# A change to a kernel

A Trainium2 kernel in Tile. Each change is traced through the code before it is run; then its result is given, and at the end why.

## The inputs

From the reference program:

~~~python
D_MODEL = 1024
BATCH = 1
SEQ = 256
DEPTH = 1
N_MEM = 256
EPS = 1e-6
NEG = -1e30
A_HEADS = 16
A_HEAD_DIM = 64
A_WIDTH = A_HEADS * A_HEAD_DIM
MOBA_BLOCK = 256
MOBA_TOPK = 3
MOBA_Q_CHUNK = 32
ROPE_THETA = 10000.0
B_HEADS = 8
B_KEY_DIM = 128
B_VAL_DIM = D_MODEL // B_HEADS
B_KEY_WIDTH = B_HEADS * B_KEY_DIM
B_VAL_WIDTH = B_HEADS * B_VAL_DIM
HGRN_CHUNK = 64
X_HEADS = 4
X_HEAD_DIM = D_MODEL // X_HEADS
FFN_HIDDEN = ((8 * D_MODEL + 3 * 256 - 1) // (3 * 256)) * 256
IN_WIDTHS = (A_WIDTH, A_WIDTH, A_WIDTH, B_KEY_WIDTH, B_KEY_WIDTH, B_VAL_WIDTH, B_VAL_WIDTH, D_MODEL, D_MODEL)
IN_WIDTH = A_WIDTH * 3 + B_KEY_WIDTH * 2 + B_VAL_WIDTH * 2 + D_MODEL * 2
kernel_name = "hybrid_moba_hgrn2_griffin_merge"
_drawn_inputs = setup_inputs
def setup_inputs(seed: int = 0) -> dict:
    key = jax.random.key(seed)
    ks = jax.random.split(key, 24)
    f32 = jnp.float32
    def w(k, shape, fan_in):
        return jax.random.normal(k, shape, f32) * (fan_in ** -0.5)
    def gain(k, shape):
        return 1.0 + 0.02 * jax.random.normal(k, shape, f32)
    x = jax.random.normal(ks[0], (BATCH, SEQ, D_MODEL), f32)
    mem = jax.random.normal(ks[1], (BATCH, N_MEM, D_MODEL), f32)
    offs = jax.random.randint(ks[2], (BATCH, 1), 0, 1024, dtype=jnp.int32)
    positions = offs + jnp.arange(SEQ, dtype=jnp.int32)[None, :]
    return {
        "x": x,
        "mem": mem,
        "positions": positions,
        "norm_mix_g": gain(ks[3], (DEPTH, D_MODEL)),
        "w_in": w(ks[4], (DEPTH, D_MODEL, IN_WIDTH), D_MODEL),
        "hgrn_lb_logits": 0.5 * jax.random.normal(ks[5], (DEPTH + 1, B_KEY_WIDTH), f32),
        "hgrn_norm_g": gain(ks[6], (DEPTH, B_VAL_WIDTH)),
        "w_br_attn": w(ks[7], (DEPTH, A_WIDTH, D_MODEL), A_WIDTH),
        "w_br_hgrn": w(ks[8], (DEPTH, B_VAL_WIDTH, D_MODEL), B_VAL_WIDTH),
        "w_out": w(ks[9], (DEPTH, D_MODEL, D_MODEL), D_MODEL),
        "norm_x_g": gain(ks[10], (DEPTH, D_MODEL)),
        "norm_mem_g": gain(ks[11], (DEPTH, D_MODEL)),
        "wq_x": w(ks[12], (DEPTH, D_MODEL, D_MODEL), D_MODEL),
        "wkv_x": w(ks[13], (DEPTH, D_MODEL, 2 * D_MODEL), D_MODEL),
        "wo_x": w(ks[14], (DEPTH, D_MODEL, D_MODEL), D_MODEL),
        "norm_ffn_g": gain(ks[15], (DEPTH, D_MODEL)),
        "w_ffn_in": w(ks[16], (DEPTH, D_MODEL, 2 * FFN_HIDDEN), D_MODEL),
        "w_ffn_out": w(ks[17], (DEPTH, FFN_HIDDEN, D_MODEL), FFN_HIDDEN),
        "final_norm_g": gain(ks[18], (D_MODEL,)),
    }
def setup_inputs(seed=0):
    import zlib
    import numpy as np
    out = dict(_drawn_inputs(seed))
    spreads = {}
    factors = {'norm_mix_g': 5.455,
     'hgrn_lb_logits': 2.782,
     'hgrn_norm_g': 7.919,
     'norm_x_g': 8.0,
     'norm_mem_g': 8.0,
     'norm_ffn_g': 17.293,
     'final_norm_g': 8.442}
    for name, (base, spread) in spreads.items():
        noise = np.random.default_rng([zlib.crc32(name.encode()), seed]).standard_normal(out[name].shape)
        drawn = base * np.exp(spread * noise) if base else spread * noise
        out[name] = __import__('jax').numpy.asarray(drawn.astype(out[name].dtype))
    for name, factor in factors.items():
        out[name] = (out[name] * factor).astype(out[name].dtype)
    return out
~~~

## The kernel

This version passes the check below. Parts that the changes do not touch are left out, as marked.

~~~python
import itertools
from contextlib import ExitStack
import numpy as np
import concourse.bass as bass
import concourse.bacc as bacc
import concourse.tile as tile
from concourse import mybir
from concourse.bass_utils import run_bass_kernel_spmd
F32 = mybir.dt.float32
F32R = mybir.dt.float32r
I32 = mybir.dt.int32
AF = mybir.ActivationFunctionType
ALU = mybir.AluOpType
AX = mybir.AxisListType
PSUM = bass.MemoryType.PSUM
S, D, NK = 256, 1024, 8
AH, HD = 16, 64
BH = 8
XH, XD = 4, 256
FH = 2816
NF = FH // 128
EPS = 1e-6
# ... lines 23 to 29 stand in the diff
TWO_PI = 6.283185307179586
RND = 12582912.0
C_ID, C_MA, C_IF = 0, 128, 512
C_W = 544
V_MIX, V_X, V_MEM, V_FFN, V_HG, V_L0, V_L1 = (8 * i for i in range(7))
def plan():
    order = []
    def tgroup(name, base):
        return [("T", name, base + c * 512, kh) for c in range(2) for kh in range(2)]
    order += [("T", "w_in", 4096 + c * 512, kh) for kh in range(2) for c in range(2)]
    order += [("F", "w_in", 3 * 1024 + c * 256) for c in range(4)]
    for base in (5, 2, 0, 1, 6):
        order += tgroup("w_in", base * 1024)
    order += tgroup("w_in", 8 * 1024) + tgroup("w_in", 7 * 1024)
# ... lines 44 to 76 left out
SPACING = 9
TURNS = {6: (0,), 10: (1,), 12: (2,), 19: (3,), 21: (4,), 28: (5,), 30: (6,), 38: (7,), 41: (8,)}
MIDWAY = {45: (9,)}
def lay(ws):
    out = np.empty((len(ORDER), 128, 2048), np.float32)
    for i, u in enumerate(ORDER):
        if u[0] == "F":
            w = ws[u[1]][:, u[2]:u[2] + 256]
            out[i].reshape(128, 8, 256)[...] = w.reshape(8, 128, 256).transpose(1, 0, 2)
        elif u[0] == "T":
            w = ws[u[1]][u[3] * 512:(u[3] + 1) * 512, u[2]:u[2] + 512]
# ... lines 88 to 93 stand in the diff
            o = out[i].reshape(128, 4, 512)
            for m in range(2):
                w = ws["w_ffn_in"][u[2] * 512:(u[2] + 1) * 512, m * FH + u[1] * 256:m * FH + (u[1] + 1) * 256]
                o[:, :, m * 256:(m + 1) * 256] = w.reshape(4, 128, 256).transpose(1, 0, 2)
        else:
            w = ws["w_ffn_out"][u[1] * 256:(u[1] + 1) * 256]
            out[i].reshape(128, 2, 1024)[...] = w.reshape(2, 128, 1024).transpose(1, 0, 2)
    return out
def constants():
    c = np.zeros((128, C_W), np.float32)
    c[:, C_ID:C_ID + 128] = np.eye(128)
# ... lines 105 to 112 left out
    for i, (L, lo, hi) in enumerate(((1, 0, 1), (2, 0, 2), (4, 2, 4), (4, 0, 2), (8, 0, 8), (16, 8, 16), (16, 0, 8))):
        m[:, i] = (p // (2 * L) == t // L) & (p % (2 * L) >= lo) & (p % (2 * L) < hi)
    return c, m.reshape(128, 448)
# ... lines 116 to 119 left out
def build(tc, A, out):
    nc = tc.nc
    V, SC, G, PE, SY = nc.vector, nc.scalar, nc.gpsimd, nc.tensor, nc.sync
    with ExitStack() as ctx:
        def pool(name, bufs, **k):
            return ctx.enter_context(tc.tile_pool(name=name, bufs=bufs, **k))
        cp = pool("cp", 1)
        wr, wh, wl = pool("wr", 3), pool("wh", 3), pool("wl", 3)
        bp = pool("bp", 1)
        ta, tb, pt = pool("ta", 7), pool("tb", 2), pool("pt", 2)
# ... lines 130 to 133 left out
        def big(tag, name, shape=(128, 8, 256), dt=F32):
            return bp.tile(list(shape), dt, name=name, tag=tag)
        def t2(name, shape=(128, 512)):
            return ta.tile(list(shape), F32, name=name, tag="ta")
        def t2b(name, shape=(128, 512)):
            return tb.tile(list(shape), F32, name=name, tag="tb")
        def small(name, shape):
            return sp.tile([128] + list(shape), F32, name=name)
        def piece(ap, a):
            flat = ap.rearrange("p c -> (p c)")
            return flat[128 * a.start:128 * a.stop].rearrange("(p c) -> p c", p=128)
        def bank(name, shape=(128, 512)):
            return sm.tile(list(shape), F32, name=name, tag="sm")
        cst = cp.tile([128, C_IF], F32, name="cst")
        gv = cp.tile([128, 90], F32, name="gv")
        lm = cp.tile([128, 448], I32, name="lm")
        ifq, posi = gv[:, 56:88], gv[:, 88:90].bitcast(I32)
        nhalf = cp.tile([128, 4], F32, name="nhalf")
        ident = cst[:, C_ID:C_ID + 128]
        H = big("B0", "H", (128, 2, 1024))
        ones = cp.tile([128, 1], F32, name="ones")
        V.memset(nhalf, -0.5)
        V.memset(ones, 1.0)
        ready = {}
        made, at = [0], [0]
        def prep(tags=None, raw=None):
            i = made[0]
            made[0] += 1
            first = i < 2
            if raw is None:
                raw = wr.tile([128, 2048], F32, name="raw", tag="raw")
            if tags is None:
                hi = wh.tile([128, 2048], F32R, name="hi", tag="hi")
                lo = wl.tile([128, 2048], F32R, name="lo", tag="lo")
            else:
                hi = big(tags[0], "hix", (128, 2048), F32R)
                lo = big(tags[1], "lox", (128, 2048), F32R)
# ... lines 171 to 197 stand in the diff
            todo = list(later)
            later.clear()
            for f in todo:
                f()
            for g in list(bg):
                if next(g, 0) == 0:
                    bg.remove(g)
        def start(g):
            bg.append(g)
# ... lines 207 to 221 stand in the diff
            u = t2("ku", (128, 256))
            SC.activation(u, ps[:, 1], AF.Copy)
            V.tensor_tensor(dst, ps[:, 0], u, op=ALU.add)
        def gemm_f(X2, evict):
            w = by_k(nxt(), 8)
            for m in range(2):
                a = slice(m * 128, (m + 1) * 128)
                ps = mm.tile([128, 2, 256], F32, name="psf", tag="mm")
                for k in range(8):
                    PE.matmul(ps, w[0][:, k, a], X2[:, :, k], start=k == 0, stop=False)
# ... lines 232 to 242 stand in the diff
            for kh in range(2):
                w = by_k(nxt(), 4)
                for t in range(2):
                    t_part(pss[t], w, X, t, kh)
                    if between:
                        between.pop(0)()
                    if kh == 1:
                        evict(t, pss[t])
                tick()
        def split(src, hi, lo, scale=None):
            if scale is None:
                SC.activation(hi, src, AF.Copy)
                V.tensor_tensor(lo, src, hi.bitcast(F32), op=ALU.subtract)
            else:
                SC.activation(hi, src, AF.Copy, scale=scale)
                V.scalar_tensor_tensor(lo, src, scale, hi.bitcast(F32), op0=ALU.mult, op1=ALU.subtract)
        def rstd_of(ssq, name, n=2, mult=1.0 / D, eps=EPS):
            v = small("v_", [n])
            V.tensor_scalar(v, ssq, mult, eps, op0=ALU.mult, op1=ALU.add)
            r = cp.tile([128, n], F32, name="r_" + name)
            G.tensor_tensor(r, v, nhalf[:, :n], op=ALU.pow)
            return r
        def rows_of(r, name, tag):
            b = bank("rb")
            for t in range(2):
                PE.transpose(b[:, t * 128:(t + 1) * 128], r[:, t:t + 1].to_broadcast([128, 128]), ident)
            o = cp.tile([128, 256], F32, name="rows_" + name, tag=tag)
            SC.activation(o, b[:, :256], AF.Copy)
            return o
        def square(raw, c):
            a = slice(2 * c, 2 * c + 2)
            SC.activation(raw[:, a], raw[:, a], AF.Square)
            if c % 2 == 1:
                b = slice(2 * c - 2, 2 * c)
                V.tensor_tensor(raw[:, a], raw[:, a], raw[:, b], op=ALU.add)
        def feature_sum(raw):
            V.tensor_tensor(raw[:, 2:4], raw[:, 2:4], raw[:, 6:8], op=ALU.add)
            V.tensor_tensor(raw[:, 2], raw[:, 2], raw[:, 3], op=ALU.add)
        def feature_rstd(raw, name):
            ps = bank("ssq", (128, 2))
            for t in range(2):
                PE.matmul(ps[:, t:t + 1], raw[:, 2, t * 128:(t + 1) * 128], ones, start=True, stop=True)
            return rstd_of(ps, name)
        XX = big("P2", "XX", (128, 2, 8, 256), F32R)
        Xh, Xl = XX[:, 0], XX[:, 1]
        X = (Xh, Xl)
# ... lines 289 to 324 stand in the diff
            posf = small("posf", [2])
            G.tensor_copy(posf, posi)
            q = cp.tile([128, 7, 2, 32], F32, name="rt")
            ang, m, mh, ml, r, t, u = (q[:, i] for i in range(7))
            for i in range(2):
                G.tensor_scalar(ang[:, i], ifq, posf[:, i:i + 1], None, op0=ALU.mult)
            def rnd(o, src, c):
                G.tensor_scalar(o, src, c, None, op0=ALU.mult)
                G.tensor_scalar(o, o, RND, None, op0=ALU.add)
                G.tensor_scalar(o, o, RND, None, op0=ALU.subtract)
# ... lines 335 to 340 left out
            G.tensor_tensor(ml, m, mh, op=ALU.subtract)
            yield 1
            acc(r, mh, -D1, ang)
            acc(r, ml, -D1, r)
            yield 1
# ... lines 346 to 349 left out
            yield 1
# ... lines 351 to 357 left out
            yield 1
# ... lines 359 to 363 left out
            for _ in range(4):
                yield 1
            tc.keep_in_program_order(SC.activation(m, r, AF.Sin))
            tc.keep_in_program_order(SC.activation(mh, t, AF.Sin))
# ... lines 368 to 376 left out
        next(rt)
        next(rt)
        lbt = cp.tile([128, 8], F32, name="lbt")
        oml = cp.tile([128, 8], F32, name="oml")
        l0, l1 = gv[:, V_L0:V_L0 + 8], gv[:, V_L1:V_L1 + 8]
        lx, le = (cp.tile([128, n], F32, name=z) for z, n in (("lx", 8), ("le", 16)))
        V.tensor_tensor(lx, l0, l1, op=ALU.max)
        V.tensor_tensor(le[:, 0:8], l0, lx, op=ALU.subtract)
        V.tensor_tensor(le[:, 8:16], l1, lx, op=ALU.subtract)
        SC.activation(le, le, AF.Exp)
# ... lines 387 to 392 left out
        QP, KS = QK[:, 0], QK[:, 1]
        QQ = big("B6", "QQ", (128, 16, 192))
        gate_a = cp.tile([128, 8], F32, name="gate_a")
        gate_b = cp.tile([128, 8], F32, name="gate_b")
        V.tensor_scalar(gate_a, oml, 0.5, None, op0=ALU.mult)
        V.tensor_tensor(gate_b, lbt, gate_a, op=ALU.add)
        v4 = "p h (a b) -> p (h a) b"
        def turned(th, c, use):
            def turn():
                for b in range(2):
                    bk = bank("fT_", (128, 2, 256))
                    for j in range(2):
                        for t in range(2):
                            PE.transpose(bk[:, j, t * 128:(t + 1) * 128],
# ... lines 407 to 409 left out
        def ev_f(c):
            th = {}
            def use(h0, bk):
                for j in range(2):
                    h = h0 + j
                    dst = fT[:, 2 * h:2 * h + 2].rearrange("p a b -> p (a b)")
                    if j == 0:
                        SC.activation(dst, bk[:, j], AF.Identity, scale=gate_a[:, h:h + 1], bias=gate_b[:, h:h + 1])
# ... lines 418 to 420 left out
                a = slice(2 * h0, 2 * h0 + 4)
                SC.activation(KS[:, a], fT[:, a], AF.Copy, scale=-1.0, bias=1.0)
            def ev(t, ps):
                th[t] = t2("fth")
                SC.activation(th[t], ps, AF.Tanh, scale=r_half[:, t:t + 1])
# ... lines 426 to 428 left out
        def ev_q(c):
            def ev(m, ps):
                a = slice(4 * c + 2 * m, 4 * c + 2 * m + 2)
                u = t2b("qu", (128, 256))
                halves(u, ps)
                V.tensor_tensor(u, u, rows_x, op=ALU.mult)
                q = QQ[:, a, 64:192]
                SC.activation(q, u.rearrange("p (a b) -> p a b", a=2), AF.Silu)
                V.tensor_tensor(QP[:, a], q, fT[:, a], op=ALU.mult)
                odd = QP[:, a].rearrange("p a (b c) -> p a b c", c=2)[:, :, :, 1]
                SC.activation(QQ[:, a, 0:64], odd, AF.Copy)
# ... lines 440 to 466 stand in the diff
            SC.activation(junk[:, t], H[:, t], AF.Square, accum_out=ssqx[:, t:t + 1])
        r_x = rstd_of(ssqx, "x")
        next(rt)
        next(rt)
        r_half = cp.tile([128, 2], F32, name="r_half")
        V.tensor_scalar(r_half, r_x, 0.5, None, op0=ALU.mult)
        ev = ev_f(0)
        for t in range(2):
            ev(t, pss[0][t])
        tick()
        w = by_k(nxt(), 4)
        ev = ev_f(1)
        for t in range(2):
            t_part(pss[1][t], w, X, t, 1)
            ev(t, pss[1][t])
# ... lines 482 to 487 left out
        Tt = big("B14", "Tt", (128, 2048))
# ... lines 489 to 498 left out
        def level_one(g, bs):
            for b in bs:
                a0 = 8 * g + 2 * b
                ps = bank("l1", (128, 2, 192))
                for j in range(2):
                    PE.matmul(ps[:, j], KS[:, a0 + j], QQ[:, a0 + j], start=True, stop=True)
                V.tensor_tensor(at3[:, a0:a0 + 2], ps[:, :, 64:192], bc(ident, 2, 1), op=ALU.mult)
                _, up = blocks(at3[:, a0:a0 + 2], 1)
                V.copy_predicated(up[:, :, :, 0], bc(lm[:, 0:64], 2, 1), ps[:, :, 0:64])
        def widen(g, L, parts="qkt"):
            ga = slice(8 * g, 8 * g + 8)
            T1 = tview(L, g).rearrange("p a (i w) -> p a i w", w=2)
            T0, Tq = T1[:, :, :, 0], T1[:, :, :, 1]
            if L < 64:
                _, qs = blocks(QP[:, ga], L)
                kf, _ = blocks(KS[:, ga], L)
# ... lines 515 to 528 left out
        def pair_queries(g, L):
            ga = slice(8 * g, 8 * g + 8)
            n = 32 // L
            mv = [QQ[:, ga, 64 * i:64 * i + 64] for i in range(3)]
            SC.activation(mv[0].rearrange("p a (i j) -> p a i j", j=L), blocks(QP[:, ga], L)[1], AF.Copy)
            widen(g, L, "qt")
            wide = blocks(QP[:, ga], 2 * L)[1]
            SC.activation(mv[1].rearrange("p a (i j) -> p a i j", j=2 * L), wide, AF.Copy)
# ... lines 537 to 539 left out
        def pair_levels(g, L, bs):
            for b in bs:
                a0 = 8 * g + 2 * b
                ps = bank("lp", (128, 2, 192))
                for j in range(2):
                    PE.matmul(ps[:, j], KS[:, a0 + j], QQ[:, a0 + j], start=True, stop=True)
# ... lines 546 to 551 left out
        def level(g, M):
            ga = slice(8 * g, 8 * g + 8)
            if M == 32:
                ps = bank("lv", (128, 8, 32))
                for j in range(8):
                    for w in range(2):
                        r = slice(64 * w, 64 * w + 32)
                        PE.matmul(ps[r, j], KS[:, 8 * g + j, r],
                                  QP[:, 8 * g + j, 64 * w + 32:64 * w + 64], start=True, stop=True)
                for w in range(2):
                    r = slice(64 * w, 64 * w + 32)
                    V.tensor_copy(at3[r, ga, 64 * w + 32:64 * w + 64], ps[r])
            elif M == 64:
                ps = bank("lv", (128, 8, 64))
                for j in range(8):
                    PE.matmul(ps[0:64, j], KS[:, 8 * g + j, 0:64], QP[:, 8 * g + j, 64:128],
                              start=True, stop=True)
                V.tensor_copy(at3[0:64, ga, 64:128], ps[0:64])
            else:
                ps = bank("lv", (128, 4, 128))
                for j in range(4):
                    PE.matmul(ps[:, j], KS[:, 8 * g + 2 * j], QP[:, 8 * g + 2 * j + 1],
                              start=True, stop=True)
                SC.activation(AT[:, 16 + 4 * g:20 + 4 * g], ps, AF.Copy)
        def hgrn():
            yield 1
            for g in range(2):
                level_one(g, (0, 1))
                yield 1
# ... lines 581 to 583 left out
                yield 1
            for L in (2, 8):
                for g in range(2):
                    pair_levels(g, L, (0, 1))
                    yield 1
# ... lines 589 to 593 left out
                    yield 1
            for M in (32, 64, 128):
                for g in range(2):
# ... lines 597 to 599 left out
                    yield 1
        def hgrn_out(obh, obl):
            for g in range(2):
                for t in range(2):
                    ps = bank("ho", (128, 4, 128))
                    for j in range(4):
                        h = 4 * g + j
                        a = slice(h * 128, (h + 1) * 128)
                        if t == 0:
                            PE.matmul(ps[:, j], AT[:, 2 * h], Vb[:, 0, a], start=True, stop=True)
                        else:
                            PE.matmul(ps[:, j], AT[:, 16 + h], Vb[:, 0, a], start=True, stop=False)
                            PE.matmul(ps[:, j], AT[:, 2 * h + 1], Vb[:, 1, a], start=False, stop=True)
                    on = t2b("hon", (128, 4, 128))
                    SC.activation(on, ps, AF.Copy)
# ... lines 615 to 617 left out
                    V.tensor_reduce(ssq, sq, axis=AX.X, op=ALU.add)
                    V.tensor_scalar(v, ssq, 1.0 / 128.0, 128.0 * EPS, op0=ALU.mult, op1=ALU.add)
                    G.tensor_tensor(r, v, nhalf, op=ALU.pow)
                    a = slice(g * 512, (g + 1) * 512)
# ... lines 622 to 624 left out
                    yield 1
            for b in range(4):
                ps = bank("hT", (128, 2, 256))
                for j in range(2):
                    h = 2 * b + j
                    for t in range(2):
                        PE.transpose(ps[:, j, t * 128:(t + 1) * 128], sog[:, t, h * 128:(h + 1) * 128], ident)
                for j in range(2):
                    h = 2 * b + j
                    split(ps[:, j], obh[:, h], obl[:, h], gv[:, V_HG + h:V_HG + h + 1])
                yield 1
        where = {u: i for i, u in enumerate(ORDER)}
        scr = {}
        def block(q, name):
            i, kh = {"11": (1, 0), "21": (1, 1), "12": (0, 0), "22": (0, 1)}[name]
            return A["w"][where["I", q + i, kh]]
        def block_sums():
            def add(t, q, name):
                tc.keep_in_program_order(G.dma_start(t, block(q, name), accum_op=ALU.add, max_dma_last_dim=8192))
# ... lines 644 to 646 left out
            for g, q in enumerate(DOUBLES):
# ... lines 648 to 650 left out
                at_step(i, lambda t=t3, q=q: tc.keep_in_program_order(SY.dma_start(t, block(q, "22"))))
                at_step(i + 6, lambda t=t1, q=q: tc.keep_in_program_order(SY.dma_start(t, block(q, "11"))))
                at_step(i + 4, lambda t=t3, q=q: add(t, q, "12"))
                at_step(i + 10, lambda t=t1, q=q: add(t, q, "12"))
                at_step(i + 8, lambda t=t2_, t3=t3: tc.keep_in_program_order(SY.dma_start(t, t3)))
                at_step(i + 12, lambda t=t2_, q=q: add(t, q, "11"))
                if g == 0:
                    t4 = dr.tile([128, 2048], F32, name="t4")
                    scr[q]["P4"] = t4
                    at_step(i + 16, lambda t=t4, t2_=t2_: tc.keep_in_program_order(SY.dma_start(t, t2_)))
                    at_step(i + 20, lambda t=t4, q=q: add(t, q, "21"))
            for i in range(max(steps) + 1):
                for f in steps.get(i, ()):
                    f()
                yield 1
# ... lines 666 to 672 left out
        next(hg)
        start(hg)
        def ev_v(dst, c, r):
            def ev(t, ps):
                SC.activation(dst[:, t, c * 512:(c + 1) * 512], ps, AF.Copy, scale=r[:, t:t + 1])
            return ev
        Vb = big("B7", "Vb", (128, 2, 1024))
        for c in range(2):
            gemm_t(X, ev_v(Vb, c, r_x))
        va = big("B4", "va", (128, 2, 1024))
        for c in range(2):
            gemm_t(X, ev_v(va, c, r_x))
        drain(rt)
# ... lines 686 to 708 left out
        def duo(hp):
# ... lines 710 to 715 left out
            for ps in ss:
                p = t2("ap", (128, 384))
                mx, nm, sums = small("amx", [2]), small("anm", [2]), small("asum", [2])
# ... lines 719 to 732 left out
            for p in pr:
                pT = bank("aT", (128, 384))
                for i in range(3):
                    a = slice(i * 128, (i + 1) * 128)
                    PE.transpose(pT[:, a], p[:, a], ident)
                q = pt.tile([128, 384], F32, name="pT", tag="pt")
                SC.activation(q, pT, AF.Copy)
                pts.append(q)
            yield 1
            po = bank("ao", (128, 256))
            for t in range(2):
                for e, (r, q) in enumerate(zip(rows, pts)):
                    h = 2 * hp + e
                    PE.matmul(po[r, t * 128:256], va[:, t, h * 64:(h + 1) * 64], q[:, 256 * t:256 + 128 * t],
                              start=t == 0, stop=t == 1, skip_group_check=True)
            split(po, oah[:, hp], oal[:, hp])
        def attention():
            yield 1
            live = []
            made = 0
            for i in range(AH):
                for g in list(live):
                    if next(g, 0) == 0:
                        live.remove(g)
                if made < AH // 2 and i % 3 != 2:
                    g = duo(made)
                    next(g)
                    live.append(g)
                    made += 1
                yield 1
            assert made == AH // 2 and not live
# ... lines 764 to 767 left out
        def ev_og(c):
            def ev(t, ps):
                th = t2("oth")
                xs = t2b("oxs")
                SC.activation(th, ps, AF.Tanh, scale=r_half[:, t:t + 1])
                SC.activation(xs, ps, AF.Copy, scale=r_half[:, t:t + 1])
# ... lines 774 to 776 left out
        for c in range(2):
            gemm_t(X, ev_og(c))
# ... lines 779 to 782 left out
        tbt = big("B14", "tbt", (128, 2, 1024))
        def ev_g(dst, c):
            def ev(t, ps):
                SC.activation(dst[:, t, c * 512:(c + 1) * 512], ps, AF.Tanh, scale=r_half[:, t:t + 1])
# ... lines 787 to 792 left out
        def ev_ya(c):
            def ev(t, ps):
                a = slice(c * 512, (c + 1) * 512)
# ... lines 796 to 798 left out
                def turn():
                    bk = bank("mT", (128, 4, 128))
                    for j in range(4):
                        PE.transpose(bk[:, j], d[:, j * 128:(j + 1) * 128], ident)
                    ks, ts = slice(4 * c, 4 * c + 4), slice(t * 128, (t + 1) * 128)
# ... lines 804 to 807 left out
        for c in range(2):
            gemm_t(X, ev_g(tbt, c))
        tat = big("B7", "tat", (128, 2, 1024))
        for c in range(2):
            gemm_t(X, ev_g(tat, c))
        drain(ho)
# ... lines 814 to 817 left out
        drain(ag)
        mraw = big("B11", "mraw")
        SY.dma_start(mraw, A["mT"])
        M2 = big("P0", "M2", (128, 2, 8, 256), F32R)
        Mh, Ml = M2[:, 0], M2[:, 1]
        def memory():
            raw = mraw
            yield 1
            yield 1
            for k in range(8):
                split(raw[:, k], Mh[:, k], Ml[:, k], gv[:, V_MEM + k:V_MEM + k + 1])
                if k % 2 == 1:
                    square(raw, k // 2)
                if k in (2, 5, 7):
                    yield 1
            feature_sum(raw)
            yield 1
            mem["r"] = feature_rstd(raw, "m")
            yield 1
# ... lines 837 to 845 left out
        ssq1 = cp.tile([128, 2, 2], F32, name="ssq1")
        ssq2 = cp.tile([128, 2, 2], F32, name="ssq2")
        def add_h(t, c, ps, scale, ssq):
            d = H[:, t, c * 512:(c + 1) * 512]
            if scale is None:
                V.tensor_tensor(d, ps, d, op=ALU.add)
            else:
                V.scalar_tensor_tensor(d, ps, scale, d, op0=ALU.mult, op1=ALU.add)
            j = t2b("hjunk")
# ... lines 855 to 862 left out
        def turn_h1(b):
            ps = bank("h1T", (128, 2, 256))
            for j in range(2):
                for t in range(2):
                    k = 2 * b + j
                    PE.transpose(ps[:, j, t * 128:(t + 1) * 128], H[:, t, k * 128:(k + 1) * 128], ident)
            for j in range(2):
                k = 2 * b + j
                split(ps[:, j], h1h[:, k], h1l[:, k], gv[:, V_X + k:V_X + k + 1])
        def h1_work():
            yield 1
            yield 1
            turn_h1(0)
            turn_h1(1)
            yield 1
            yield 1
            turn_h1(2)
            turn_h1(3)
            one["r16"] = cp.tile([128, 2], F32, name="r16")
# ... lines 882 to 887 left out
        drain(mg)
# ... lines 889 to 892 left out
        def ev_sum(dh, dl, c):
            def ev(m, ps):
                t = t2b("kx", (128, 256))
                halves(t, ps)
                d = 2 * c + m
                SC.activation(dh[:, d], t, AF.Copy)
                G.tensor_tensor(dl[:, d], t, dh[:, d].bitcast(F32), op=ALU.subtract)
# ... lines 900 to 903 left out
        vxl = big("B14", "vxl", (128, 2, 1024), F32R)
        pp = big("P2", "pp", (128, 2, 4, 2, 256), F32R)
        ph, pl = pp[:, 0], pp[:, 1]
        def ev_vx(c):
            def ev(t, ps):
                a = slice(c * 512, (c + 1) * 512)
# ... lines 910 to 912 left out
        drain(h1g)
        def scores(x):
            ps = bank("xs", (128, 2, 256))
            for t in range(2):
                a = slice(t * 128, (t + 1) * 128)
                for i in range(2):
                    k = 2 * x + i
                    mm3t(ps[:, t], qxh[:, k, a], qxl[:, k, a], kxh[:, k], kxl[:, k], i == 0, i == 1)
            mx, s = small("xmx", [2]), small("xsum", [2])
            p = t2("xp", (128, 2, 256))
            for t in range(2):
                V.tensor_tensor_reduce(out=p[:, t], in0=ps[:, t], in1=mem["rows"], op0=ALU.mult, op1=ALU.max,
                                       scale=1.0, scalar=-3e38, accum_out=mx[:, t:t + 1])
            V.scalar_tensor_tensor(mx, mx, -1.0, one["r16"], op0=ALU.mult, op1=ALU.mult)
            for t in range(2):
                SC.activation(p[:, t], p[:, t], AF.Exp, scale=one["r16"][:, t:t + 1], bias=mx[:, t:t + 1],
# ... lines 929 to 932 left out
            yield 1
            yield 1
            pT = bank("xT", (128, 2, 256))
            for m in range(2):
                for t in range(2):
                    PE.transpose(pT[:, m, t * 128:(t + 1) * 128], p[:, t, m * 128:(m + 1) * 128], ident)
            split(pT, ph[:, x], pl[:, x])
        sg = []
        for c in range(4):
# ... lines 942 to 944 left out
            later.append(lambda g=g: (next(g), start(g)))
# ... lines 946 to 948 left out
        def pv(x):
            po = bank("xo", (128, 2, 256))
            for i in range(2):
                a = slice(x * 256 + i * 128, x * 256 + (i + 1) * 128)
                for m in range(2):
                    mm3(po[:, i], vxh[:, m, a], vxl[:, m, a], ph[:, x, m], pl[:, x, m], m == 0, m == 1)
            split(po, oxh[:, 2 * x:2 * x + 2], oxl[:, 2 * x:2 * x + 2])
        for x in range(XH):
            for g in sg[:x + 2]:
                drain(g)
# ... lines 959 to 968 stand in the diff
        gfin = gf[:, 0:1024]
        SY.dma_start(gfin, A["gfin"].to_broadcast([128, 1024]))
        H2 = big("P2", "H2", (128, 2, 8, 256), F32R)
        h2h, h2l = H2[:, 0], H2[:, 1]
        drain(bs)
        px = big("P1", "px", (128, 4096), F32R)
        made_u, pair, blk = [0], {}, {}
        homes = itertools.cycle(("B12", "B6"))
        raws = itertools.chain((None,) * 6 + ("B6", None, "B12", None), itertools.cycle(("B10", "B11", None, None, None)))
        PAIRS = [None, None, None, "px", ("B7", "B14"), ("B10", "B11")]
        def halve(raw, n):
            def pin(z):
                if n in PINNED:
                    tc.keep_in_program_order(z)
            tags = PAIRS[n] if n < 6 else PAIRS[n % 4 + 2 if n % 4 == 1 else 0]
            if tags == "px":
                hi, lo = px[:, 0:2048], px[:, 2048:4096]
            elif tags:
                hi, lo = (big(tag, name, (128, 2048), F32R) for tag, name in zip(tags, ("hix", "lox")))
            else:
                hi = wh.tile([128, 2048], F32R, name="hi", tag="hi")
                lo = wl.tile([128, 2048], F32R, name="lo", tag="lo")
            for c in range(2):
                a = slice(c * 1024, (c + 1) * 1024)
                pin(SC.activation(hi[:, a], raw[:, a], AF.Copy))
            pieces = 2 if n < 2 else 1
            w = 2048 // pieces
            for c in range(pieces):
                a = slice(c * w, (c + 1) * w)
                pin(V.tensor_tensor(lo[:, a], raw[:, a], hi[:, a].bitcast(F32), op=ALU.subtract))
            return hi, lo
        def fetch(src):
            tag = next(raws)
            raw = wr.tile([128, 2048], F32, name="raw", tag="raw") if tag is None else big(tag, "rawx", (128, 2048))
            SY.dma_start(raw, src)
            return raw
        def operand(q, name):
            if name == "P2" and q != DOUBLES[0]:
                blk[q] = big(next(homes), "b21", (128, 2048))
                tc.keep_in_program_order(SY.dma_start(blk[q], block(q, "21")))
# ... lines 1009 to 1013 left out
        def prep_u(upto):
            while made_u[0] <= min(upto, len(units) - 1):
# ... lines 1016 to 1018 left out
                raw = operand(u[1], u[2]) if u[0] == "P" else fetch(A["w"][where[u]])
                pair[n] = halve(raw, n)
                if u[0] == "P" and u[1] in blk and u[2] == "P2":
                    G.dma_start(raw, scr[u[1]]["P6"], accum_op=ALU.add)
        def wo_part(ps, t, c, kh):
            t_part(ps, wo[2 * c + kh], (oxh, oxl), t, kh)
        ssq2 = cp.tile([128, 4], F32, name="ssq2")
        v2 = cp.tile([128, 2], F32, name="v2")
        r2 = cp.tile([128, 2], F32, name="r2")
        h2g = {}
        def add_h2(t, c, ps):
            d = H[:, t, c * 512:(c + 1) * 512]
            V.tensor_tensor(d, ps, d, op=ALU.add)
            SC.activation(t2b("hjunk"), d, AF.Square, scale=1.0 / 32.0, accum_out=ssq2[:, 2 * t + c:2 * t + c + 1])
        def rstd_h2(t):
# ... lines 1034 to 1037 left out
            for c in range(2):
                n = t2("hn")
                SC.activation(n, H[:, t, c * 512:(c + 1) * 512], AF.Copy, scale=r2[:, t:t + 1])
                hn.append(n)
            return hn
        def turn_h2(t, hn):
            for c in range(2):
                ks, ts = slice(4 * c, 4 * c + 4), slice(t * 128, (t + 1) * 128)
                bk = bank("h2T", (128, 4, 128))
                for j in range(4):
                    PE.transpose(bk[:, j], hn[c][:, j * 128:(j + 1) * 128], ident)
                g = t2("h2g", (128, 4, 128))
                V.tensor_tensor(g, bk, bc(gv[:, V_FFN + 4 * c:V_FFN + 4 * c + 4], 128, 2), op=ALU.mult)
                SC.activation(h2h[:, ks, ts], g, AF.Copy)
                V.tensor_tensor(h2l[:, ks, ts], g, h2h[:, ks, ts].bitcast(F32), op=ALU.subtract)
                h2g[t, c] = g
        hn0 = None
        for t in range(2):
            for c in range(2):
# ... lines 1057 to 1059 left out
                for kh in range(2):
                    wo_part(ps, t, c, kh)
# ... lines 1062 to 1068 left out
        def gate(o, t, sign=1.0):
            ps = psi.pop((o, t))
            g = t2b("fg", (128, 256))
            SC.activation(g, ps[:, 0:256], AF.Silu, scale=sign)
# ... lines 1073 to 1078 left out
        def turn_hid(o):
            bk = mm.tile([128, 2, 256], F32, name="hidT", tag="mm")
            u = hm.pop(o)
            for t in range(2):
                for j in range(2):
                    PE.transpose(bk[:, j, t * 128:(t + 1) * 128], u[:, t, j * 128:(j + 1) * 128], ident)
            z = o // 2 % 2
            if z not in hids:
                hids[z] = big(("B7", "B14")[z], "hids", (128, 2, 2, 2, 256), F32R)
# ... lines 1088 to 1090 left out
        def out_part(o, w, t, c, home=None, u=0, v=512):
            if home is None and (t, c) not in acc:
                acc[t, c] = bank("acc")
            ps = home or acc[t, c]
            ts, cs = slice(t * 128, (t + 1) * 128), slice(c * 512 + u, c * 512 + v)
            for k in range(2):
                hh, hl = hid[o][:, 0, k], hid[o][:, 1, k]
                mm3t(ps, hh[:, ts], hl[:, ts], w[0][:, k, cs], w[1][:, k, cs],
                     (o == 0 or home is not None) and k == 0, k == 1 and o >= NF // 2 - (2 if t and c else 1))
        def ffn_in(n, t):
            _, o, kh = units[n]
            if kh == 0:
                psi[o, t] = mm.tile([128, 512], F32, name="psi", tag="mm")
            t_part(psi[o, t], by_k(pair[n], 4), X2, t, kh)
            if kh == 1:
                gate(o, t)
        SS = big("P0", "SS", (128, 2, 4, 4, 128), F32R)
        def token_sums():
            a11, a12, a21, a22 = (h2g[t, c] for t in range(2) for c in range(2))
            def put(i, g):
                SC.activation(SS[:, 0, i], g, AF.Copy)
                V.tensor_tensor(SS[:, 1, i], g, SS[:, 0, i].bitcast(F32), op=ALU.subtract)
            V.tensor_tensor(a22, a22, a21, op=ALU.subtract)
            s2 = t2("s2", (128, 4, 128))
            V.scalar_tensor_tensor(s2, a22, -1.0, a11, op0=ALU.mult, op1=ALU.subtract)
            put(1, s2)
            yield
            V.tensor_tensor(a21, a11, a21, op=ALU.subtract)
            put(2, a21)
            put(0, a22)
            V.scalar_tensor_tensor(a12, s2, -1.0, a12, op0=ALU.mult, op1=ALU.subtract)
            put(3, a12)
        def tokens(name):
            if name in ("P1", "P2", "P4"):
                t, kh = {"P1": (0, 0), "P2": (0, 1), "P4": (1, 1)}[name]
                return [[z[:, 4 * kh + k, t * 128:(t + 1) * 128] for k in range(4)] for z in X2]
            i = {"P5": 0, "P6": 1, "P7": 2, "P3": 3}[name]
            return [[SS[:, z, i, k] for k in range(4)] for z in range(2)]
        def product(ps, name, w, first):
            xh, xl = tokens(name)
            for k in range(4):
                for i, (x, z) in enumerate(((xh, w[0]), (xh, w[1]), (xl, w[0]))):
                    PE.matmul(ps, x[k], z[:, k], start=first and k == 0 and i == 0, stop=k == 3 and i == 2,
                              skip_group_check=not first)
        bank_of, kept = {}, {}
        def keep(key, ps, home):
            SC.activation(home, ps, AF.Copy)
            kept[key] = home
        def whole(q, t, ps, key):
            c = t2("fc")
            if key == "4":
                V.scalar_tensor_tensor(c, ps, -1.0, kept.pop(key), op0=ALU.mult, op1=ALU.subtract)
# ... lines 1143 to 1146 left out
        def ffn_product(n):
            _, q, name = units[n]
            w = by_k(pair[n], 4)
            key = {"P1": "A", "P6": "A", "P5": "A", "P3": "A", "P2": "B", "P7": "F", "P4": "F"}[name]
            first = name in ("P1", "P2", "P7")
            if first:
                bank_of[key] = mm.tile([128, 512], F32, name="pq" + key, tag="mm")
            ps = bank_of[key]
            product(ps, name, w, first)
# ... lines 1156 to 1173 left out
                    out_part(units[n][1], w, t, c)
                if t == 0:
                    for o in MIDWAY.get(n, ()):
                        turn_hid(o)
        prep_u(4)
        ffn_product(0)
        prep_u(5)
        ffn_product(1)
        turn_h2(1, hn1)
        prep_u(6)
        sums = token_sums()
# ... lines 1185 to 1191 stand in the diff
        for n in range(4, len(units) - 2):
            if n != 6:
                prep_u(max(n + 3, min(n + 4, 9)))
            for o in TURNS.get(n, ()):
                turn_hid(o)
            prep_u(n + 3)
            u = units[n]
            if u[0] == "I":
                for t in range(2):
                    ffn_in(n, t)
            elif u[0] == "P":
# ... lines 1203 to 1215 left out
        ends = [mm.tile([128, 256], F32, name="end", tag="mm") for _ in range(2)]
        for i in range(2):
            out_part(n, wb, 1, 1, ends[i], 256 * i, 256 * i + 256)
        ssq3 = cp.tile([128, 5], F32, name="ssq3")
        hg3 = {i: big(tag, "hg3", (128, 512)) for tag, i in zip(("B10", "B11", "B12"), ((0, 0), (0, 1), (1, 0)))}
        v3 = cp.tile([128, 3], F32, name="v3")
        rs = [cp.tile([128, 1], F32, name="r_f%d" % t) for t in range(2)]
        def add_out(ps, t, u, w):
            d = H[:, t, u:w]
            V.tensor_tensor(d, ps, d, op=ALU.add)
        def mean_part(i, t, u, w):
            SC.activation(t2b("hjunk")[:, :w - u], H[:, t, u:w], AF.Square, scale=1.0 / 32.0,
                          accum_out=ssq3[:, i:i + 1])
        def gain(t, c):
            a = slice(c * 512, (c + 1) * 512)
            G.tensor_tensor(hg3[t, c], H[:, t, a], gfin[:, a], op=ALU.mult)
        def power(t, i):
            G.tensor_tensor(rs[t], v3[:, i:i + 1], nhalf[:, :1], op=ALU.pow)
        def send(eng, t, u, w):
            eng.dma_start(out[t * 128:(t + 1) * 128, u:w], H[:, t, u:w])
        E = mybir.EngineType
        with tc.manual_schedule(engines={E.Activation, E.DVE, E.Pool, E.SP}):
# ... lines 1238 to 1246 left out
            SC.activation(H[:, 0, 0:512], hg3[0, 0], AF.Copy, scale=rs[0])
            send(SY, 0, 0, 512)
# ... lines 1249 to 1254 left out
            V.tensor_scalar(H[:, 0, 512:1024], hg3[0, 1], rs[0], None, op0=ALU.mult)
            send(SY, 0, 512, 1024)
# ... lines 1257 to 1259 left out
            SC.activation(H[:, 1, 0:512], hg3[1, 0], AF.Copy, scale=rs[1])
            send(SC, 1, 0, 512)
            for i in range(2):
                a = slice(512 + 256 * i, 768 + 256 * i)
                V.scalar_tensor_tensor(H[:, 1, a], H[:, 1, a], rs[1], gfin[:, a], op0=ALU.mult, op1=ALU.mult)
                send(SY, 1, a.start, a.stop)
def kernel(**inputs):
    a = {k: np.asarray(v) for k, v in inputs.items()}
    def cols(v):
        return v.reshape(8, 128).T
    def tokens(v):
        return np.ascontiguousarray(v[0].reshape(2, 128, D).transpose(1, 0, 2))
    def feats(v):
        return np.ascontiguousarray(v[0].T.reshape(8, 128, S).transpose(1, 0, 2))
    def by_piece(v):
        return np.concatenate([v[:, i:j].reshape(-1) for i, j in TOKENS]).reshape(128, 8 * S)
    ws = {k: a[k][0] for k in ("w_in", "w_br_attn", "w_br_hgrn", "w_out", "wq_x", "wkv_x", "wo_x",
                               "w_ffn_in", "w_ffn_out")}
    cst, lm = constants()
    lg = a["hgrn_lb_logits"]
    positions = np.ascontiguousarray(a["positions"][0].reshape(2, 128).T).astype(np.int32, copy=False)
    arrays = {
        "w": lay(ws),
        "xT": by_piece(feats(a["x"])),
        "x0g": np.ascontiguousarray(np.concatenate([feats(a["x"])[:, 0], cols(a["norm_mix_g"][0])], axis=1)),
        "xtok": tokens(a["x"]),
        "mT": feats(a["mem"]),
        "gv": np.ascontiguousarray(np.concatenate(
            [cols(a[k][0]) for k in ("norm_mix_g", "norm_x_g", "norm_mem_g", "norm_ffn_g", "hgrn_norm_g")]
            + [cols(lg[0]), cols(lg[1]), cst[:, C_IF:], positions.view(np.float32)], axis=1)),
        "gfin": np.ascontiguousarray(a["final_norm_g"].reshape(1, D)),
        "cst": np.ascontiguousarray(cst[:, :C_IF]),
# ... lines 1292 to 1297 left out
    with tile.TileContext(nc) as tc:
        with tc.manual_schedule(engines={mybir.EngineType.PE}):
            build(tc, aps, out)
    r = run_bass_kernel_spmd(nc, [arrays], core_ids=[0])
    return r.results[0]["out"].reshape(1, S, D)
~~~

## The check

Each version is built for the chip and then run in the instruction-level simulator with its race detector on. The run must end, and the outputs must be finite and agree with the reference within bounds. A version can fail by a data race, a semaphore race, a deadlock, NaN or inf, wrong values, a read of memory that it has not written, or a refusal by the build. The simulator fills memory that was never written with NaN and refuses most reads of bytes that still belong to an earlier tile. Tile gives a tile its slot at its first write; tiles of one tag take their slots in the order in which the code first writes them, while other ready work may be reordered; a deadlock over slots is found when the kernel is built.

## Change 1, to the kernel above

~~~diff
--- before.py
+++ after.py
@@ -23,7 +23,7 @@
 NEG = -1e30
 LEAD = 2
 TOKENS = ((0, 1), (1, 2), (2, 4), (4, 8))
-WARM = 15
+WARM = 17
 PIECES = (4, 2, 2)
 D1, D2, D3, D4 = 6434.0, -0.01824188232421875, -3.5660341382026672e-06, 2.549093241608853e-10
 C1, C2, C3 = 6.28125, 0.0019354820251464844, -1.748455600074497e-07
@@ -88,6 +88,8 @@
             if i < 3:
                 n = PIECES[i]
                 out[i].reshape(n, 128, 4 // n, 512)[...] = w.reshape(n, 4 // n, 128, 512).transpose(0, 2, 1, 3)
+                if i == 0:
+                    out[i].reshape(4, 2, 128, 256)[0] = w[:128].reshape(128, 2, 256).transpose(1, 0, 2)
             else:
                 out[i].reshape(128, 4, 512)[...] = w.reshape(4, 128, 512).transpose(1, 0, 2)
         elif u[0] == "I":
@@ -171,27 +173,21 @@
             pieces = 4 if first else 2
             n = 2048 // pieces
             sent = PIECES[i] if i < len(PIECES) else 1
-            for c in range(sent if 0 < i < len(PIECES) else 0):
+            for c in range(sent if i < len(PIECES) else 0):
                 a = slice(c * 2048 // sent, (c + 1) * 2048 // sent)
                 SY.dma_start(raw[:, a], piece(A["w"][i], a))
             if sent == 1:
                 SY.dma_start(raw, A["w"][i])
             for c in range(pieces):
                 a = slice(c * n, (c + 1) * n)
-                if i == 0:
-                    SY.dma_start(raw[:, a], piece(A["w"][i], a))
-                    yield
                 SC.activation(hi[:, a], raw[:, a], AF.Copy)
                 V.tensor_tensor(lo[:, a], raw[:, a], hi[:, a].bitcast(F32), op=ALU.subtract)
             ready[i] = (hi, lo)
-        def run(g):
-            for _ in g:
-                pass
         def nxt(lead=LEAD):
             i = at[0]
             at[0] += 1
             while made[0] <= min(i + lead, len(ORDER) - 1):
-                run(prep())
+                prep()
             return ready.pop(i)
         bg, later = [], []
         def tick():
@@ -207,15 +203,16 @@
         def drain(g):
             if g in bg:
                 bg.remove(g)
-            run(g)
+            for _ in g:
+                pass
         def mm3(ps, lh, ll, rh, rl, first, last):
             PE.matmul(ps, lh, rh, start=first, stop=False)
             PE.matmul(ps, lh, rl, start=False, stop=False)
             PE.matmul(ps, ll, rh, start=False, stop=last)
-        def mm3t(ps, xh, xl, h, l, first, last):
-            PE.matmul(ps, xh, h, start=first, stop=False)
-            PE.matmul(ps, xh, l, start=False, stop=False)
-            PE.matmul(ps, xl, h, start=False, stop=last)
+        def mm3t(ps, xh, xl, h, l, first, last, **how):
+            PE.matmul(ps, xh, h, start=first, stop=False, **how)
+            PE.matmul(ps, xh, l, start=False, stop=False, **how)
+            PE.matmul(ps, xl, h, start=False, stop=last, **how)
         def by_k(w, k):
             return tuple(t.rearrange("p (k c) -> p k c", k=k) for t in w)
         def halves(dst, ps):
@@ -232,11 +229,11 @@
                     PE.matmul(ps[:, 0], w[1][:, k, a], X2[:, 0, k], start=False, stop=k == 7)
                 evict(m, ps)
             tick()
-        def t_part(ps, w, X, t, kh):
+        def t_part(ps, w, X, t, kh, **how):
             a = slice(t * 128, (t + 1) * 128)
             for k in range(4):
                 kk = kh * 4 + k
-                mm3t(ps, X[0][:, kk, a], X[1][:, kk, a], w[0][:, k], w[1][:, k], kk == 0, kk == 7)
+                mm3t(ps, X[0][:, kk, a], X[1][:, kk, a], w[0][:, k], w[1][:, k], kk == 0, kk == 7, **how)
         def gemm_t(X, evict, between=()):
             between = list(between)
             pss = [mm.tile([128, 512], F32, name="pst", tag="mm") for _ in range(2)]
@@ -289,36 +286,59 @@
         xraw = big("P1", "xraw")
         x0g = big("B4", "x0g", (128, 264))
         SC.dma_start(x0g, A["x0g"])
-        zero, still = t2b("zero", (128, 256)), tb.tile([128, 256], F32R, name="still", tag="tb")
-        V.memset(zero, 0.0)
-        V.tensor_copy(still, zero)
+        still = nc.const_aps.tensor(1.0, (128, 256), mybir.dt.bfloat16)
         warm = bank("warm", (128, 256))
         for _ in range(WARM):
             PE.matmul(warm, still[:, :128], still, start=True, stop=True)
-        opening = [prep(), prep(raw=big("B14", "raw1", (128, 2048)))]
-        def part_x(k):
-            g1, xk = x0g[:, 256 + k:257 + k], xraw[:, k] if k else x0g[:, 0:256]
-            if k:
-                SC.activation(Xh[:, k], xk, AF.Copy, scale=g1)
-            else:
-                V.tensor_scalar(Xh[:, k], xk, g1, None, op0=ALU.mult)
-            V.scalar_tensor_tensor(Xl[:, k], xk, g1, Xh[:, k].bitcast(F32), op0=ALU.mult, op1=ALU.subtract)
+        warm_act = cp.tile([128, 1], F32, name="warm_act")
+        SC.activation(warm_act, ones, AF.Exp)
         def take_x(eng, a, b):
             eng.dma_start(xraw[:, a:b].rearrange("p k c -> p (k c)"), piece(A["xT"], slice(256 * a, 256 * b)))
-        warm_act = cp.tile([128, 1], F32, name="warm_act")
-        SC.activation(warm_act, ones, AF.Exp)
-        for piece_x in TOKENS[1:3]:
-            take_x(SC, *piece_x)
-        SC.dma_start(gv, A["gv"])
-        for k in range(4):
-            next(opening[0])
-            part_x(k)
-        run(opening[0])
-        run(opening[1])
-        for piece_x in TOKENS[3:]:
-            take_x(SY, *piece_x)
+        def x_hi(k, vector=False):
+            g1, xk = x0g[:, 256 + k:257 + k], xraw[:, k] if k else x0g[:, 0:256]
+            if vector:
+                return V.tensor_scalar(Xh[:, k], xk, g1, None, op0=ALU.mult)
+            return SC.activation(Xh[:, k], xk, AF.Copy, scale=g1)
+        def x_lo(k):
+            g1, xk = x0g[:, 256 + k:257 + k], xraw[:, k] if k else x0g[:, 0:256]
+            return V.scalar_tensor_tensor(Xl[:, k], xk, g1, Xh[:, k].bitcast(F32), op0=ALU.mult, op1=ALU.subtract)
+        w0 = [pool.tile([128, 2048], t, name=n, tag=n) for pool, t, n in ((wr, F32, "raw"), (wh, F32R, "hi"), (wl, F32R, "lo"))]
+        made[0] = 1
+        ready[0] = w0[1:]
+        cuts = [slice(0, 256), slice(256, 512)] + [slice(512 * k, 512 * k + 512) for k in range(1, 4)]
+        def w_in(a):
+            SY.dma_start(w0[0][:, a], piece(A["w"][0], a))
+        def w_hi(a):
+            return SC.activation(w0[1][:, a], w0[0][:, a], AF.Copy)
+        def w_lo(a):
+            return V.tensor_tensor(w0[2][:, a], w0[0][:, a], w0[1][:, a].bitcast(F32), op=ALU.subtract)
+        take_x(SC, 1, 2)
+        for a in cuts[:3]:
+            w_in(a)
+        take_x(SY, 2, 4)
+        for a in cuts[3:]:
+            w_in(a)
+        pin = tc.keep_in_program_order
+        pin(x_hi(0, True))
+        pin(x_lo(0))
+        pin(w_hi(cuts[0]))
+        pin(w_hi(cuts[1]))
+        pin(x_hi(1, True))
+        pin(x_lo(1))
+        pin(w_hi(cuts[2]))
+        pin(w_lo(cuts[0]))
+        pin(w_lo(cuts[1]))
+        for k in (2, 3):
+            pin(x_hi(k))
+            pin(x_lo(k))
+            pin(w_hi(cuts[k + 1]))
+            pin(w_lo(cuts[k]))
+        pin(w_lo(cuts[4]))
+        prep(raw=big("B14", "raw1", (128, 2048)))
+        take_x(SY, 4, 8)
         for k in range(4, 8):
-            part_x(k)
+            x_hi(k)
+            x_lo(k)
         Ct = cp.tile([128, 2, 64], F32, name="Ct")
         St = cp.tile([128, 2, 64], F32, name="St")
         def rope_tables():
@@ -440,27 +460,31 @@
             return ev
         ws = [by_k(ready.pop(i), 4) for i in range(2)]
         at[0] = 2
-        run(prep())
-        run(prep())
+        prep()
+        SY.dma_start(H, A["xtok"])
+        SY.dma_start(gv, A["gv"])
         SY.dma_start(cst, A["cst"])
-        SY.dma_start(H, A["xtok"])
-        run(prep())
+        prep()
+        prep()
         SY.dma_start(lm, A["lm"])
         pss = [[mm.tile([128, 512], F32, name="psg", tag="mm") for _ in range(2)] for _ in range(2)]
         for i in range(9):
             if i < 8:
                 c, k = i // 4, i % 4
                 for z in (Xh, Xl):
-                    for t in range(2):
-                        PE.matmul(pss[c][t], z[:, k, t * 128:(t + 1) * 128], ws[c][0][:, k],
-                                  start=z is Xh and k == 0, stop=False)
+                    for a in (slice(0, 256), slice(256, 512)) if i == 0 and z is Xh else (slice(0, 512),):
+                        for t in range(2):
+                            PE.matmul(pss[c][t][:, a], z[:, k, t * 128:(t + 1) * 128], ws[c][0][:, k, a],
+                                      start=z is Xh and k == 0 and a.start == 0, stop=False,
+                                      skip_group_check=c == 0)
             if i > 0:
                 c, k = (i - 1) // 4, (i - 1) % 4
                 for t in range(2):
-                    PE.matmul(pss[c][t], Xh[:, k, t * 128:(t + 1) * 128], ws[c][1][:, k], start=False, stop=False)
+                    PE.matmul(pss[c][t], Xh[:, k, t * 128:(t + 1) * 128], ws[c][1][:, k], start=False, stop=False,
+                              skip_group_check=c == 0)
         w = by_k(nxt(), 4)
         for t in range(2):
-            t_part(pss[0][t], w, X, t, 1)
+            t_part(pss[0][t], w, X, t, 1, skip_group_check=True)
         ssqx = small("ssqx", [2])
         junk = big("P1", "junk", (128, 2, 1024))
         for t in range(2):
@@ -959,10 +983,10 @@
             pv(x)
         i0 = at[0]
         while made[0] < i0 + 2:
-            run(prep())
+            prep()
         for tags in (("B10", "B11"), ("B12", "B6")):
             if made[0] < i0 + 4:
-                run(prep(tags))
+                prep(tags)
         wo = [by_k(ready.pop(i0 + i), 4) for i in range(4)]
         at[0] += 4
         gf = big("B4", "gf", (128, 2048))
@@ -1185,7 +1209,7 @@
         ffn_in(2, 0)
         next(sums)
         ffn_in(3, 0)
-        run(sums)
+        drain(sums)
         for n in (2, 3):
             ffn_in(n, 1)
         prep_u(7)
~~~

### Trace

1. The diff, hunk by hunk.
 - `WARM` goes 15 to 17: more matmuls into the `warm` bank.
 - `lay`: the first quarter of `out[0]` is re-laid as two 128x256 halves.
 - `prep`: the `yield` and the per-piece load of i == 0 go, so it becomes a plain function; `run` is removed.
 - `drain` inlines the loop; `mm3t` and `t_part` take `**how`.
 - Opening: `still` becomes a bf16 constant; tile 0 is loaded and split by hand (`w0`, tags raw, hi, lo); splits are pinned; the early `SC.dma_start(gv, A["gv"])` is removed.
 - Before the gate GEMM: `prep` calls become direct; `H` and then `gv` are loaded on SY; tile 0's first moving operand is cut in two column halves; group checks are skipped.
 - Tail: `run(prep())` becomes `prep()`, `run(sums)` becomes `drain(sums)`.

2. Does the host layout match the loads? `out[0]` holds 128*2048 = 262144 values, and `reshape(4, 2, 128, 256)[0]` is the first 65536. The assigned value `w[:128].reshape(128, 2, 256).transpose(1, 0, 2)` has shape (2, 128, 256). On the chip, `piece(A["w"][0], a)` with a = 0:256 takes flat 0:32768 as 128x256, which is half 0; a = 256:512 takes half 1. The third cut, 512:1024, takes flat 65536:131072 as 128x512, the old piece 1. The last, 1536:2048, is old piece 3. Layout and loads agree.

3. Is any column of tile 0 left unsplit? `w_hi` runs on cuts 0, 1, 2, then `cuts[k + 1]` for k = 2, 3, which is 3 and 4. `w_lo` runs on 0, 1, then `cuts[k]` = 2 and 3, then 4. All five ranges of both halves are written before the GEMM reads them. For x, k = 0 and 1 go through the explicit lines, 2 and 3 through the loop, 4 to 7 through the last loop. `xraw` slice 0 is unwritten, but k = 0 reads `x0g[:, 0:256]`. Slices 1, 2:4 and 4:8 come from three `take_x` calls, each written before its reader in program order.

4. Can the pins form a cycle? On ACT the pinned order is hi0, hi1, hi2, x2, hi3, x3, hi4. On DVE it is x0 hi, x0 lo, x1 hi, x1 lo, lo0, lo1, x2 lo, lo2, x3 lo, lo3, lo4. Each `lo` needs an ACT result traced before it, and each ACT entry needs only loads. SY issues cuts 0 to 2, x 2:4, cuts 3 and 4. Every edge points backward, so no cycle follows.

5. Slots of tags raw, hi and lo: three each. Tile 0 takes one of each; tile 1 takes hi and lo with raw in B14; `made[0] = 1` gives `prep` index 1. Tile 2 takes the third hi. Tiles 3 and 4 wait for tiles 0 and 1, which the gate GEMM releases without needing tiles 3 or 4 first. `ready[0] = w0[1:]` is a two-element list, which `by_k` unrolls as it did the tuple.

6. Split accumulation: does the second half lose or double its sum? For i = 0 and Xh, the order is a = 0:256 for t = 0, 1, then 256:512 for t = 0, 1. Only the first has `start`. Per the Trainium skill's PSUM page, a first matmul clears the written-bits of the whole 2 KiB bank, and a later matmul without it overwrites where the bit is clear. So columns 256 to 511 overwrite, and Xl then adds to all 512. Each t owns its own bank. The middle trip i = 4 has c = 1, k = 0 and one full-width start for bank set 1, while the second half adds tile 0's lo k = 3. At i = 8 only the lo pass of c = 1, k = 3 remains. `t_part` with kh = 1 has kk 4 to 7, start never true. The sums hold.

7. `still` is bf16 for both operands, width 256, into fp32 PSUM; nobody printed reads `warm`. The vector zero fill leaves with its tiles and no other reader of them is printed.

8. The moved `gv` load: who reads it before the write? `gv` is a cp tile made by `gv = cp.tile([128, 90], F32, name="gv")`, and `ifq` and `posi` are views of it. In the new order the only printed load is `SY.dma_start(gv, A["gv"])`, after `at[0] = 2` and the following `prep()`. Statements earlier at the same level of `build` are: `next(rt)` twice, and the `lbt` section.

9. First trip of `rt`: the generator starts with `posf = small("posf", [2])` and `G.tensor_copy(posf, posi)`, with no `yield` in front. That reads gv columns 88:90. Next it forms `ang` from `ifq`, columns 56:88. Then, outside any function, `l0, l1 = gv[:, V_L0:V_L0 + 8], gv[:, V_L1:V_L1 + 8]` is read by `V.tensor_tensor(lx, l0, l1, op=ALU.max)` and the two subtractions. All are traced before the DMA.

10. Could dependency tracking move the load ahead? Dependencies are recorded from accesses in traced order, so a read followed by a write gives write-after-read: the DMA must wait for these reads. Nothing makes a reader wait for a later write. `x0g` carries its own gain columns, so the x split is safe, but it supplies neither the positions nor the logits. In the old code the load stood before `rope_tables`, and that line is gone. The left-out lines are untouched and the old code needed its one printed load; none is shown to refill gv.

11. Remaining places: `drain(sums)` exhausts the generator since it is not in `bg`; the tail `prep(tags)` calls now run directly. Any use of `run` in left-out lines cannot be seen.

12. Weighing: the layout, pins, slots and split accumulation hold. The reads of `gv` by `posi`, `ifq`, `l0` and `l1` precede its only visible write on every schedule, so the bytes have not been written, and a tile with no write yet has no slot. The expected report is a read of never-written memory, before any NaN could reach an output. A builder objection to the same read is a smaller possibility.

Verdict before the run: it reads memory that it has not written, or goes out of bounds (chance of passing: 4 in 100).

### Result

The version read memory that it had not written, or went out of bounds.

~~~text
RuntimeError: Attempt to read data for sbuf tensor gv_93 (id: 7) accessed memory that's uninitialized
~~~

## Trying a fix

Steps 8, 9 and 12 found this fault: `gv_93` in the message is the tile `gv`, whose only printed load follows its readers. The repair must supply the load before `next(rt)`; placing it after `take_x(SY, 4, 8)` keeps it on SY, behind the opening loads.

~~~diff
--- before.py
+++ after.py
@@ -337,4 +337,5 @@
         prep(raw=big("B14", "raw1", (128, 2048)))
         take_x(SY, 4, 8)
+        SY.dma_start(gv, A["gv"])
         for k in range(4, 8):
             x_hi(k)
@@ -463,5 +464,4 @@
         prep()
         SY.dma_start(H, A["xtok"])
-        SY.dma_start(gv, A["gv"])
         SY.dma_start(cst, A["cst"])
         prep()
~~~

The load of all 90 columns now precedes the reads through `posi`, `ifq`, `l0` and `l1`, so each reader waits for it. The tile `gv` is the same one in `cp`, so no space is added, and the DMA waits on no compute result. The remaining risk is a second fault that this stop hid, such as in the split accumulation of tile 0 or in left-out lines; the trace found those printed parts sound, so a pass is likely. Chance of passing: 90 in 100.

The patched version passed the check.

The run confirms that the missing order was the whole of what the check objected to; the patched version was not run on a chip. The patch cures the fault: the readers now follow the load. It gives up the place behind `H`, as its load now stands in the code ahead of tile 2's loads and of `H`. No second place needs mending. The other hunks passed together, and no run tested one alone.

## Why change 1 failed

Tile orders accesses by the order in which they are traced, so a later write can wait for an earlier read but cannot feed it. That the readers here came before the write is shown by the code order and borne out by the message. Before the change, the early load on SC stood ahead of `rope_tables` and protected the same readers.

A chip would be harmed: positions, frequencies and gate logits would be whatever SBUF held, since the only printed load follows the reads.

The trace in hindsight. Both forecasts were right. Steps 8 to 10 decided the case. Step 4 says of DVE that "Each `lo` needs an ACT result"; that is false for x0 lo and x1 lo, whose `Xh` comes from `V.tensor_scalar` on DVE through `x_hi(0, True)` and `x_hi(1, True)`. Those are pinned just ahead, so no cycle follows.

Step 11 gives a wrong reason: `drain` runs its generator to the end whether or not it is in `bg`; its conclusion holds. The layout of step 2, the slots of step 5 and the split start of step 6 are kept by the patched version, so its pass settles them for the simulator. Step 11 could not see whether left-out lines use `run`; the patched version lacks `run` too and passes, which closes that doubt.

To carry over. When a load is moved later in a Tile kernel, list every view of its tile, such as `posi`, `ifq`, `l0` and `l1` here, and check that each reader, a generator's first `next` included, is still written after the load.
